# A change to a kernel

A Trainium2 kernel in raw Bass. Each change is traced through the code before it is run; then its result is given, and at the end why.

## The inputs

From the reference program:

~~~python
D_MODEL = 2048
BATCH = 1
SEQ = 256
DEPTH = 1
CHUNK = 64
EPS = 1e-6
ATTN_HEADS = 16
ATTN_KV_HEADS = 2
ATTN_HEAD_DIM = 64
ATTN_GROUP = ATTN_HEADS // ATTN_KV_HEADS
ATTN_WIDTH = ATTN_HEADS * ATTN_HEAD_DIM
ATTN_KV_WIDTH = ATTN_KV_HEADS * ATTN_HEAD_DIM
WINDOW = 128
WINDOW_CHUNKS = WINDOW // CHUNK
HG_WIDTH = D_MODEL - ATTN_WIDTH
HG_EXPAND = 128
HG_HEADS = HG_WIDTH // HG_EXPAND
HG_KEY_DIM = HG_EXPAND
HG_VAL_DIM = HG_WIDTH // HG_HEADS
HG_KEY_WIDTH = HG_HEADS * HG_KEY_DIM
D_MIX = ATTN_WIDTH + HG_WIDTH
D_FF = 5632
CONV_WIDTH = 3
SPLIT_SIZES = (ATTN_WIDTH, ATTN_KV_WIDTH, ATTN_KV_WIDTH, HG_KEY_WIDTH, HG_KEY_WIDTH, HG_WIDTH, HG_WIDTH)
SPLIT_POINTS = tuple(int(s) for s in np.cumsum(SPLIT_SIZES)[:-1])
D_IN_PROJ = int(sum(SPLIT_SIZES))
kernel_name = "hybrid_swa_hgrn2_convffn"
_drawn_inputs = setup_inputs
def setup_inputs(seed: int = 0) -> dict:
    key = jax.random.key(seed)
    ks = jax.random.split(key, 16)
    nrm = jax.random.normal
    return {
        "x": nrm(ks[0], (BATCH, SEQ, D_MODEL), jnp.float32),
        "attn_norm": 1.0 + 0.02 * nrm(ks[1], (DEPTH, D_MODEL), jnp.float32),
        "w_in": nrm(ks[2], (DEPTH, D_MODEL, D_IN_PROJ), jnp.float32) * D_MODEL ** -0.5,
        "q_norm": 1.0 + 0.02 * nrm(ks[3], (DEPTH, ATTN_HEAD_DIM), jnp.float32),
        "k_norm": 1.0 + 0.02 * nrm(ks[4], (DEPTH, ATTN_HEAD_DIM), jnp.float32),
        "attn_sinks": 0.5 * nrm(ks[5], (DEPTH, ATTN_HEADS), jnp.float32),
        "hg_lb_logits": 0.5 * nrm(ks[6], (DEPTH + 1, HG_KEY_WIDTH), jnp.float32),
        "hg_norm": 1.0 + 0.02 * nrm(ks[7], (DEPTH, HG_VAL_DIM), jnp.float32),
        "w_out": nrm(ks[8], (DEPTH, D_MIX, D_MODEL), jnp.float32) * D_MIX ** -0.5,
        "ffn_norm": 1.0 + 0.02 * nrm(ks[9], (DEPTH, D_MODEL), jnp.float32),
        "w_ffn_up": nrm(ks[10], (DEPTH, D_MODEL, 2 * D_FF), jnp.float32) * D_MODEL ** -0.5,
        "ffn_conv_w": nrm(ks[11], (DEPTH, CONV_WIDTH, 2 * D_FF), jnp.float32) * CONV_WIDTH ** -0.5,
        "ffn_conv_b": 0.01 * nrm(ks[12], (DEPTH, 2 * D_FF), jnp.float32),
        "w_ffn_down": nrm(ks[13], (DEPTH, D_FF, D_MODEL), jnp.float32) * D_FF ** -0.5,
    }
def setup_inputs(seed=0):
    import zlib
    import numpy as np
    out = dict(_drawn_inputs(seed))
    spreads = {}
    factors = {'attn_norm': 3.967,
     'q_norm': 8.0,
     'k_norm': 8.0,
     'attn_sinks': 8.0,
     'hg_norm': 6.236,
     'ffn_norm': 11.593,
     'ffn_conv_b': 24.499}
    for name, (base, spread) in spreads.items():
        noise = np.random.default_rng([zlib.crc32(name.encode()), seed]).standard_normal(out[name].shape)
        drawn = base * np.exp(spread * noise) if base else spread * noise
        out[name] = __import__('jax').numpy.asarray(drawn.astype(out[name].dtype))
    for name, factor in factors.items():
        out[name] = (out[name] * factor).astype(out[name].dtype)
    return out
~~~

## The kernel

This version passes the check below. Parts that the changes do not touch are left out, as marked.

~~~python
import concourse.bass as bass
from concourse import mybir
from contextlib import ExitStack
F32 = mybir.dt.float32
F32R = mybir.dt.float32r
I32 = mybir.dt.int32
ACT = mybir.ActivationFunctionType
ALU = mybir.AluOpType
AX = mybir.AxisListType.X
P = 128
D_MODEL, SEQ, CHUNK = 2048, 256, 64
EPS = 1e-6
HEADS, KV_HEADS, HEAD_DIM = 16, 2, 64
HG_HEADS, HG_DIM = 8, 128
D_FF, CONV = 5632, 3
KT = D_MODEL // P
KT_FF = D_FF // P
TT = SEQ // P
RING = 4
HALF_UNIT = 512
FREE = 1
BANK_PAIRS = 2
GC = 256
GT = 512
# ... lines 25 to 37 left out
UP_GROUPS = D_FF // GC
OUT_GROUPS = D_MODEL // GT
COLUMN_TILES = [slice(0, HALF), slice(HALF, P)]
NARROW_TILES = [slice(k, k + NARROW) for k in range(0, P, NARROW)]
CHUNKS = KT // 4
Q_F0 = 1 + Q_GROUPS
QUADS_OUT = KT // 8
# ... lines 45 to 51 stand in the diff
KEYS = 2 * P
PENALTIES = 12
FAR = -1e34
ROW = P * 4
EXP_MAX = 2.0 ** 62
FORGET_MIN = 2.0 ** -63
def hybrid_layer(nc, x, attn_norm, w_in, q_norm, k_norm, sinks, lb_logits, hg_norm, w_out,
                 ffn_norm, w_up, conv_w, conv_b, w_down, out):
    ctx = ExitStack()
    with ctx:
        def sb(name, shape, dt=F32):
            return ctx.enter_context(nc.sbuf_tensor(name, shape, dt))
        def sem(name):
            return ctx.enter_context(nc.semaphore(name))
        def align_next(name):
            start = nc.sbuf_base + -nc.sbuf_base % 32
            if start % ROW:
                sb(name, [P, (-start % ROW) // 4])
# ... lines 70 to 75 stand in the diff
        ident = sb("ident", [P, P])
        head_mean = sb("head_mean", [P, P])
        all_mean = sb("all_mean", [P, P])
        neg_sink = sb("neg_sink", [P, HEADS])
        sink = sb("sink", [P, HEADS])
        eps = sb("eps", [P, 1])
        rows = sb("rows", [P, 1 + 1 + CONV, P])
        N_SMALL = 2 * HG_HEADS + 3 + 2 * KT
# ... lines 84 to 104 left out
        def region(name, size):
            align_next("ahead_of_" + name)
            sb(name, [P, size // 4])
            return [nc.sbuf_base - size, nc.sbuf_base]
        def sb_at(place, name, shape, dt=F32):
            size = 4
            for n in shape[1:]:
                size *= n
            start = place[0]
            place[0] += size
            place[0] += -place[0] % ROW
            assert place[0] <= place[1], name
            return nc.alloc_sbuf_tensor_at(name, shape, dt, offset=start)
        small = region("small_region", 8448)
        place = list(small)
# ... lines 120 to 123 left out
        place = list(small)
        U = sb_at(place, "U", [P, 2, SEQ + 2])
        C = sb_at(place, "C", [P, 2, 2, SEQ])
        large = region("large_region", KT_FF * 2 * SEQ * 4)
        place = list(large)
# ... lines 129 to 149 left out
        penalty = sb_at(ahead_of_e, "penalty", [P, PENALTIES, KEYS])
        place = list(setup_place)
        apart = sb_at(place, "apart", [P, KEYS])
        place = [large[0] + KT // 2 * 2 * SEQ * 4, large[0] + KT * 2 * SEQ * 4]
        kz = sb_at(place, "kz", [P, KV_HEADS * 2, SEQ])
        vt = sb_at(place, "vt", [P, 3, P])
        QN = sb_at(place, "QN", [P, 2, SEQ])
        PR = sb_at(place, "PR", [P, 4, KEYS])
        top = sb_at(place, "top", [P, 4, TT])
        place = list(setup_place)
        PT = sb_at(place, "PT", [P, 2, 2, 2, 2, P])
        exp_sink = sb("exp_sink", [P, 2, TT, 4])
        den = sb("den", [P, 2, TT, 4])
        place = list(shared)
# ... lines 164 to 169 stand in the diff
        units_split = sem("units_split")
        units_used = sem("units_used")
        groups_evacuated = sem("groups_evacuated")
        x_loaded = [sem(f"x_loaded{t}") for t in range(TT)]
        second_gains_loaded = sem("second_gains_loaded")
        gains_loaded, small_loaded, conv_loaded = sem("gains_loaded"), sem("small_loaded"), sem("conv_loaded")
        ident_made, banks_cleared, mean_cleared, all_mean_made = (
            sem("ident_made"), sem("banks_cleared"), sem("mean_cleared"), sem("all_mean_made"))
        pool_done, masks_made, cols_made, params_made = (
            sem("pool_done"), sem("masks_made"), sem("cols_made"), sem("params_made"))
        setup_step, mask_step, dist_made = sem("setup_step"), sem("mask_step"), sem("dist_made")
        param_step, param_exp = sem("param_step"), sem("param_exp")
        rows_transposed, xk_cleared = sem("rows_transposed"), sem("xk_cleared")
        w_in_taken = sem("w_in_taken")
        half_hi, half_split = sem("half_hi"), sem("half_split")
        penalties_made, q_eps_from = sem("penalties_made"), sem("q_eps_from")
        x_squared, x_summed, x_rms, x_rs, row_spread, row_made = (
            sem("x_squared"), sem("x_summed"), sem("x_rms"), sem("x_rs"),
            sem("row_spread"), sem("row_made"))
        x_transposed, h_hi, h_lo, u_summed = (
            sem("x_transposed"), sem("h_hi"), sem("h_lo"), sem("u_summed"))
        att_squared, att_mean, att_ln, att_rs, k_normed = (
            sem("att_squared"), sem("att_mean"), sem("att_ln"), sem("att_rs"), sem("k_normed"))
        kz_made, v_transposed, vt_made = (
            sem("kz_made"), sem("v_transposed"), sem("vt_made"))
        scores_made, biased, max_made, top_made = (
            sem("scores_made"), sem("biased"), sem("max_made"), sem("top_made"))
        exp_made, p_transposed, pt_made, pv_made = (
            sem("exp_made"), sem("p_transposed"), sem("pt_made"), sem("pv_made"))
        sink_made, den_summed, den_inverted, p_scaled = (
            sem("sink_made"), sem("den_summed"), sem("den_inverted"), sem("p_scaled"))
        att_hi, att_lo = sem("att_hi"), sem("att_lo")
        sg_clamped, sg_exp, sg_ln, sg_made = (
            sem("sg_clamped"), sem("sg_exp"), sem("sg_ln"), sem("sg_made"))
        forget_scaled, forget_made, log_made, k_made, sum_made = (
            sem("forget_scaled"), sem("forget_made"), sem("log_made"), sem("k_made"), sem("sum_made"))
        exponents_made, decays_made, silu_q, q_scaled, silu_g = (
            sem("exponents_made"), sem("decays_made"), sem("silu_q"), sem("q_scaled"), sem("silu_g"))
        centre_made = sem("centre_made")
        halves_copied, halves_added = sem("halves_copied"), sem("halves_added")
        v_made, levels_made, st_written, st_turn, st_made, negated = (
            sem("v_made"), sem("levels_made"), sem("st_written"), sem("st_turn"), sem("st_made"),
            sem("negated"))
        o_made, o_squared, o_ln, o_rs = sem("o_made"), sem("o_squared"), sem("o_ln"), sem("o_rs")
        o_gated, o_turned, hg_hi, hg_lo = sem("o_gated"), sem("o_turned"), sem("hg_hi"), sem("hg_lo")
# ... lines 215 to 222 stand in the diff
        w_out_v = w_out.rearrange("(k p) n -> p k n", p=P)
        w_up_v = w_up.rearrange("(k p) n -> p k n", p=P)
        w_down_v = w_down.rearrange("(k p) n -> p k n", p=P)
        x_v = x.rearrange("(t p) n -> p t n", p=P)
        out_v = out.rearrange("(t p) n -> p t n", p=P)
        def pair_of(group):
            b = 2 * ((group + 1) % BANK_PAIRS)
            return bank[b], bank[b + 1]
        bank_x = [bank[4], bank[5], bank[6], bank[7], bank[1], bank[2], bank[3], bank[4]]
        X_BANKS = 7
        bank_rows = bank[5]
        bank_s, bank_p = bank[2:4], bank[4:6]
        low_banks, high_banks = [bank[0], bank[6]], [bank[1], bank[7]]
# ... lines 236 to 243 left out
        bank_scores = [bank[2:4], bank[4:6]]
        bank_o = bank[4]
        IG_QUADS = [Q_F0 + 4 * j + c for j in range(PAIRS) for c in (2, 3)]
        OF_I, OF_G = slice(0, GC), slice(GC, 2 * GC)
        CROSS, WITHIN = slice(P, 2 * P), 2 * P
        def loads_until(quad):
            if isinstance(quad, int):
                return quad + 1 + sum(q <= quad for q in IG_QUADS)
# ... lines 252 to 257 stand in the diff
        block = ctx.enter_context(nc.Block())
        @block.sync
        def _(sp):
            def load_unit(quad, i, view, row, rows_n, col, cols_n):
                sp.wait_ge(units_split, quad * RING + i + 1)
                sp.dma_start(raw[:, i, :].rearrange("p (k n) -> p k n", k=rows_n),
                             view[:, row:row + rows_n, bass.ds(col, cols_n)]).then_inc(loaded[i], 16)
            def load_channels(quad, view, col):
                for i in range(RING):
                    load_unit(quad, i, view, 4 * i, 4, col, GC)
            for t in range(TT):
                sp.dma_start(xt[:, t, :], x_v[:, t, :]).then_inc(x_loaded[t], 16)
# ... lines 270 to 272 left out
            for i in range(2):
                c = slice(i * HEAD_DIM, (i + 1) * HEAD_DIM)
                sp.dma_start(rows[Q_GAIN:Q_GAIN + 1, 0, c], q_norm).then_inc(small_loaded, 16)
                sp.dma_start(rows[K_GAIN:K_GAIN + 1, 0, c], k_norm).then_inc(small_loaded, 16)
            sp.dma_start(rows[HG_GAIN:HG_GAIN + 1, 0, :], hg_norm).then_inc(small_loaded, 16)
# ... lines 278 to 283 left out
            sp.dma_start(sink[:, :], sinks.broadcast_to([P, HEADS])).then_inc(conv_loaded, 16)
            with sp.Fori(0, Q_GROUPS) as g:
                load_channels(g + 1, w_in_v, g * GC + COL_Q)
            def load_i_and_g(quad, j):
                for u in range(2 * RING):
                    q, i = quad + u // RING, u % RING
                    sp.wait_ge(units_split, q * RING + i + 1)
                    for k in range(2):
                        sp.dma_start(raw[:, i, k * GT:(k + 1) * GT].rearrange("p (a n) -> p a n", a=2),
                                     w_ig_v[:, 2 * u + k, :, bass.ds(j * GC, GC)]).then_inc(loaded[i], 16)
            load_channels(Q_F0, w_in_v, COL_HF)
            load_channels(Q_F0 + 1, w_in_v, COL_HQ)
            with sp.Fori(0, PAIRS - 1) as j:
                load_i_and_g(j * 4 + Q_F0 + 2, j)
                load_channels(j * 4 + Q_F0 + 4, w_in_v, j * GC + COL_HF + GC)
                load_channels(j * 4 + Q_F0 + 5, w_in_v, j * GC + COL_HQ + GC)
            load_i_and_g(Q_OUT - 2, PAIRS - 1)
            with sp.Fori(0, OUT_GROUPS) as n:
                for c in range(QUADS_OUT):
                    for i in range(RING):
                        load_unit(n * QUADS_OUT + Q_OUT + c, i, w_out_v, 8 * c + 2 * i, 2, n * GT, GT)
# ... lines 305 to 315 stand in the diff
            pool.sem_inc(units_used, RING)
            pool.sem_inc(groups_evacuated, BANK_PAIRS)
            for s in (st_made, ab_made):
                pool.sem_inc(s, FREE)
            pool.memset(ident[:, :], 0.0).then_inc(setup_step, 1)
            pool.wait_ge(setup_step, 1)
            pool.affine_select(out=ident[:, :], in_=ident[:, :], compare_op=ALU.not_equal, fill=1.0,
# ... lines 323 to 359 left out
        def _(act):
# ... lines 361 to 365 left out
            def make_hi(quad, i):
                act.wait_ge(loaded[i], loads_until(quad) * 16)
                act.wait_ge(units_used, quad * RING + i + 1)
                act.copy(w_hi[:, i, :], raw[:, i, :]).then_inc(units_hi, 1)
# ... lines 370 to 394 left out
            act.wait_ge(loaded[0], loads_until(0) * 16)
            act.copy(w_hi[:, 0, 0:HALF_UNIT], raw[:, 0, 0:HALF_UNIT]).then_inc(half_hi, 1)
            act.copy(w_hi[:, 0, HALF_UNIT:], raw[:, 0, HALF_UNIT:]).then_inc(units_hi, 1)
# ... lines 398 to 418 left out
            def spread_row(n):
                act.wait_ge(row_spread, n + 1)
                act.copy(x_rms_row[:, :], bank[6][:, 0:SEQ]).then_inc(row_made, 1)
# ... lines 422 to 441 left out
            act.copy(vt[:, :, :].rearrange("p t c -> p (t c)"), bank_p[0][:, 0:3 * P]).then_inc(vt_made, 1)
            make_hi(2, 1)
            make_hi(2, 2)
            def copy_halves(quad, n, banks):
                act.wait_ge(units_used, (quad + 2) * RING)
# ... lines 447 to 452 left out
                for b in range(2):
                    act.copy(RS[:, b * SEQ:(b + 1) * SEQ], banks[b][:, SEQ:2 * SEQ]).then_inc(halves_copied, 1)
# ... lines 455 to 498 left out
            def sigmoid_exp(taken, src):
                act.wait_ge(w_in_taken, taken)
                act.activation(SG[:, :], src, ACT.Exp, scale=-1.0).then_inc(sg_exp, 1)
# ... lines 502 to 511 left out
            def q_slot(j, quad, attention_ends=False):
# ... lines 513 to 518 left out
                for h in range(2):
                    act.activation(FE[:, h, :], SG[:, h * SEQ:(h + 1) * SEQ], ACT.Identity,
                                   scale=one_lb[:, bass.ds(j * 2 + h, 1)],
                                   bias=lb[:, bass.ds(j * 2 + h, 1)]).then_inc(forget_scaled, 1)
# ... lines 523 to 555 left out
            def f_slot_of_next(j, quad, last=False):
                act.wait_ge(units_used, (quad + 1) * RING)
# ... lines 558 to 593 left out
            def second_norm(n):
                act.wait_ge(groups_evacuated, G_OUT + n + 1 + BANK_PAIRS)
# ... lines 596 to 620 left out
            def last_tap(n, ab, g):
                act.wait_ge(groups_evacuated, n + BANK_PAIRS + G_UP + 1)
                for c in range(2):
                    col = g * 2 + ab * (N_CONV // 2) + c
                    act.activation(C[:, ab, c, :], U[:, c, 2:SEQ + 2], ACT.Identity,
                                   scale=cols[:, bass.ds(col + conv_col(2), 1)],
                                   bias=cols[:, bass.ds(col + C_BIAS, 1)]).then_inc(tap2, 1)
# ... lines 628 to 637 left out
            def b_work(g, quad):
# ... lines 639 to 641 left out
                make_hi(quad, 2)
                act.wait_ge(ab_made, g + 1 + FREE)
                act.copy(gated[:, bass.ds(g * 2, 2), 0:SEQ], C[:, 1, :, :]).then_inc(gated_hi, 1)
                make_hi(quad, 3)
            with act.Fori(0, UP_GROUPS - 1) as g:
                a_work(g, g * 2 + Q_UP + 2)
# ... lines 648 to 668 stand in the diff
                dve.wait_ge(units_hi, quad * RING + i + 1)
                dve.tensor_tensor(w_lo[:, i, :], raw[:, i, :], w_hi[:, i, :].bitcast(F32), ALU.subtract)\
                    .then_inc(units_split, 1)
            def evacuate(group, n, units, dst):
                dve.wait_ge(units_used, units + RING)
                b0, b1 = pair_of(group)
                dve.tensor_reduce(dst[:, 0, :], b0[:, :].rearrange("p (h t) -> p t h", h=2), AX, ALU.add)
                dve.tensor_reduce(dst[:, 1, :], b1[:, :].rearrange("p (h t) -> p t h", h=2), AX, ALU.add)\
                    .then_inc(u_summed, 1)
                dve.wait_ge(u_summed, n + 1)
                dve.tensor_tensor(dst, dst, x_rms_row[:, :].rearrange("p (c t) -> p c t", c=1)
                                  .broadcast_to([P, 2, SEQ]), ALU.mult).then_inc(groups_evacuated, 1)
# ... lines 681 to 700 left out
            def take(quad, src, dst):
                dve.wait_ge(units_used, (quad + 2) * RING)
# ... lines 703 to 705 left out
            def take_halves(n, banks, dst):
                add_halves(n, banks, dst).then_inc(halves_added, 1)
# ... lines 708 to 726 left out
            dve.tensor_copy(cols[:, 0:KT], bank[0][:, 0:KT]).then_inc(cols_made, 1)
# ... lines 728 to 730 left out
            dve.tensor_tensor(w_lo[:, 0, 0:HALF_UNIT], raw[:, 0, 0:HALF_UNIT], w_hi[:, 0, 0:HALF_UNIT].bitcast(F32),
                              ALU.subtract).then_inc(half_split, 1)
            dve.wait_ge(units_hi, 1)
            dve.tensor_tensor(w_lo[:, 0, HALF_UNIT:], raw[:, 0, HALF_UNIT:], w_hi[:, 0, HALF_UNIT:].bitcast(F32),
                              ALU.subtract).then_inc(units_split, 1)
# ... lines 736 to 742 left out
            first, second = slice(0, CHUNK), slice(CHUNK, P)
            later = apart[first, P:KEYS]
            dve.tensor_scalar(later, far[first], float(CHUNK), None, ALU.add).then_inc(dist_made, 1)
# ... lines 746 to 750 left out
            dve.memset(dist[first, CHUNK:P], FAR).then_inc(dist_made, 1)
# ... lines 752 to 758 left out
            dve.tensor_reduce(ss[:, :], ss_part[:, :, 0:2], AX, ALU.add).then_inc(q_eps_from, 1)
            dve.wait_ge(q_eps_from, 1)
            dve.tensor_scalar(q_eps[:, :], ss[:, :], EPS / D_MODEL, EPS * EPS, ALU.mult, ALU.add).then_inc(x_summed, 1)
# ... lines 762 to 769 left out
            dve.tensor_tensor(lb_t[:, 2, :], l1, lb_t[:, 0, :], ALU.subtract).then_inc(param_step, 1)
            dve.wait_ge(param_exp, 1)
            dve.tensor_tensor(lb_t[:, 3, :], lb_t[:, 1, :], lb_t[:, 2, :], ALU.add).then_inc(param_step, 1)
# ... lines 773 to 777 left out
            dve.tensor_scalar(one_lb[:, :], lb[:, :], -1.0, 1.0, ALU.mult, ALU.add).then_inc(params_made, 1)
# ... lines 779 to 797 left out
            def bias_and_max(g, pair):
                first = g * 4 + 2 * pair
# ... lines 800 to 813 left out
                dve.wait_ge(biased, first + 2)
                if g:
                    dve.wait_ge(sink_made, first - 2)
# ... lines 817 to 892 left out
            def q_slot(j, quad, attention_ends=False):
# ... lines 894 to 929 left out
                dve.scalar_tensor_tensor(QB[:, :].rearrange("p (n w) -> p n w", w=BLOCK), in_blocks, 2.0,
                                         centre.broadcast_to([P, 2 * SEQ // BLOCK, BLOCK]),
                                         ALU.mult, ALU.subtract).then_inc(exponents_made, 1)
# ... lines 933 to 955 left out
            def gather_scores(j, h):
# ... lines 957 to 966 left out
                for l, w in enumerate(MASKED_LEVELS):
# ... lines 968 to 970 left out
                    dve.sem_inc(st_turn, 1)
# ... lines 972 to 977 left out
                dve.sem_inc(st_turn, 1)
# ... lines 979 to 1019 left out
            def add_to_x(group, units, n):
                dve.wait_ge(units_used, units + RING)
                c = bass.ds(n * GT, GT)
                for t in range(TT):
                    last = dve.tensor_tensor(xt[:, t, c], xt[:, t, c], pair_of(group)[t][:, :], ALU.add)
                last.then_inc(groups_evacuated, 1)
# ... lines 1026 to 1042 left out
            dve.wait_ge(x_squared, 2 * TT + TT * OUT_GROUPS)
            dve.tensor_reduce(ss[:, :], ss_part[:, :, :], AX, ALU.add).then_inc(x_summed, 1)
# ... lines 1045 to 1047 left out
            def taps(n, ab, g, quad):
                dst = U[:, :, 2:SEQ + 2]
                evacuate(G_UP + ab, n, (n + Q_UP + 1) * RING, dst)
                make_lo(quad, 0)
                for tap, before, after in ((1, tap2, tap1), (0, tap1, tap0)):
                    for c in range(2):
                        col = g * 2 + ab * (N_CONV // 2) + c + conv_col(tap)
                        dve.wait_ge(before, n * 2 + c + 1)
                        dve.scalar_tensor_tensor(C[:, ab, c, :], U[:, c, tap:tap + SEQ],
                                                 cols[:, bass.ds(col, 1)], C[:, ab, c, :],
                                                 ALU.mult, ALU.add).then_inc(after, 1)
# ... lines 1059 to 1063 left out
            def b_work(g, quad):
# ... lines 1065 to 1072 left out
                dve.tensor_tensor(gated[:, bass.ds(g * 2, 2), SEQ:2 * SEQ], C[:, 1, :, :],
                                  gated[:, bass.ds(g * 2, 2), 0:SEQ].bitcast(F32), ALU.subtract)\
                    .then_inc(gated_lo, 1)
                make_lo(quad, 3)
            with dve.Fori(0, UP_GROUPS - 1) as g:
                a_work(g, g * 2 + Q_UP + 2)
# ... lines 1079 to 1098 stand in the diff
                return pe.transpose(dst, src, ident[0:n, 0:n])
            def keep_busy(times):
                for _ in range(times):
                    pe.matmul(bank[7][:, 0:P], all_mean[:, :], all_mean[:, :], start=True, stop=True)
            def turn_x(n, t):
                for i in range(2):
                    last = transpose(bank_x[n][:, i * SEQ + t * P:i * SEQ + (t + 1) * P],
                                     xt[:, t, (2 * n + i) * P:(2 * n + i + 1) * P])
                if t == TT - 1:
                    last.then_inc(x_transposed, 1)
            def second_norm(n):
                pe.wait_ge(groups_evacuated, G_OUT + n + 1 + BANK_PAIRS)
# ... lines 1111 to 1117 left out
            def unit_channels(quad, i, banks, in_the_middle=None):
                pe.wait_ge(units_split, quad * RING + i + 1 + RING)
# ... lines 1120 to 1141 left out
                last.then_inc(units_used, 1)
            def k_tile_w_in(i, tile, k, dst):
                x_hi, x_lo = hs[:, tile, 0:SEQ], hs[:, tile, SEQ:2 * SEQ]
                for b in range(2):
                    c = slice(k * GC + b * P, k * GC + (b + 1) * P)
                    o = dst[:, b * SEQ:(b + 1) * SEQ]
                    pe.matmul(o, w_hi[:, i, c], x_hi, start=(tile == 0 and b == 0), stop=False,
                              skip_group_check=True)
                    pe.matmul(o, w_hi[:, i, c], x_lo, start=False, stop=False, skip_group_check=True)
                    last = pe.matmul(o, w_lo[:, i, c], x_hi, start=False, stop=(tile == KT - 1),
                                     skip_group_check=True)
                return last
            def unit_w_in(quad, i, dst):
                pe.wait_ge(units_split, quad * RING + i + 1 + RING)
# ... lines 1156 to 1162 stand in the diff
                    for k in range(2):
                        hi, lo = w_hi[:, i, k * GT:(k + 1) * GT], w_lo[:, i, k * GT:(k + 1) * GT]
                        x_hi = src[:, k0 + k, t * P:(t + 1) * P]
                        x_lo = src[:, k0 + k, SEQ + t * P:SEQ + (t + 1) * P]
# ... lines 1167 to 1174 stand in the diff
            pe.wait_ge(ident_made, 1)
            pe.wait_ge(banks_cleared, 1)
            pe.wait_ge(gains_loaded, 16)
            transpose(bank[0][:, 0:KT], rows[0:KT, 0, :], KT).then_inc(rows_transposed, 1)
            keep_busy(3)
            pe.wait_ge(x_loaded[0], 16)
# ... lines 1181 to 1185 left out
            def first_unit(i):
                for k in range(4):
                    if k == 0:
# ... lines 1189 to 1191 left out
                        else:
                            pe.wait_ge(units_split, i + 1 + RING)
                    if k == 2:
                        pe.wait_ge(h_lo, 2 * i + 2)
                        if i == 0:
                            pe.wait_ge(units_split, 1 + RING)
                    last = k_tile_w_in(i, 4 * i + k, k, bank[0])
                last.then_inc(units_used, 1)
# ... lines 1200 to 1287 left out
            def attention(g, quad):
                dst = banks_att[quad]
# ... lines 1290 to 1307 left out
            def unit_i_and_g(quad, i, j, u):
                pe.wait_ge(units_split, quad * RING + i + 1 + RING)
                for t in range(TT):
                    for k in range(2):
                        hi, lo = w_hi[:, i, k * GT:(k + 1) * GT], w_lo[:, i, k * GT:(k + 1) * GT]
                        x_hi = hs[:, 2 * u + k, t * P:(t + 1) * P]
                        x_lo = hs[:, 2 * u + k, SEQ + t * P:SEQ + (t + 1) * P]
# ... lines 1315 to 1318 left out
                last.then_inc(units_used, 1)
# ... lines 1320 to 1413 left out
            for n in range(OUT_GROUPS):
                pe.wait_ge(groups_evacuated, G_OUT + n + 1)
                for u in range(KT // 2):
                    if n == 0 and 2 * u >= KT // 2:
                        pe.wait_ge(hg_lo, u - KT // 4 + 1)
# ... lines 1419 to 1425 left out
            def turn_last():
                second_norm(OUT_GROUPS - 1)
            pe.wait_ge(groups_evacuated, G_UP + 1)
            for i in range(RING):
                pe.wait_ge(h_lo, (CHUNKS + i + 1) * TT)
                unit_channels(Q_UP, i, pair_of(G_UP), turn_last if i == 1 else None)
            pe.wait_ge(groups_evacuated, G_UP + 2)
            for i in range(RING):
                unit_channels(Q_UP + 1, i, pair_of(G_UP + 1))
                if i == 0:
                    spread_rms(1)
            with pe.Fori(1, UP_GROUPS) as g:
                for ab in range(2):
# ... lines 1439 to 1453 stand in the diff
def kernel(**inputs):
    import numpy as _np
    import concourse.bacc as _bacc
    from concourse import mybir as _mybir
    from concourse.bass_utils import run_bass_kernel_spmd as _run
    nc = _bacc.Bacc("TRN2", target_bir_lowering=False, num_devices=1)
# ... lines 1460 to 1471 left out
~~~

## The check

Each version is built for the chip and then run in the instruction-level simulator with its race detector on. The run must end, and the outputs must be finite and agree with the reference within bounds. A version can fail by a data race, a semaphore race, a deadlock, NaN or inf, wrong values, a read of memory that it has not written, or a refusal by the build. The simulator fills memory that was never written with NaN and refuses most reads of bytes that still belong to an earlier tile.

## Change 1, to the kernel above

~~~diff
--- before.py
+++ after.py
@@ -45,7 +45,10 @@
 Q_OUT = Q_F0 + 4 * PAIRS
 Q_UP = Q_OUT + QUADS_OUT * OUT_GROUPS
 Q_DOWN = Q_UP + 2 * UP_GROUPS
-DOWN_UNITS = KT_FF // 2
+QUADRUPLES = KT_FF // 2
+COLUMN_PAIRS = OUT_GROUPS // 2
+SEVEN_PRODUCTS = list(range(6, 20, 2))
+SEVENS = len(SEVEN_PRODUCTS)
 G_OUT = 0
 G_UP = G_OUT + OUT_GROUPS
 G_DOWN = G_UP + 2 * UP_GROUPS
@@ -70,6 +73,7 @@
         align_next("ahead_of_tiles")
         xt = sb("xt", [P, TT, D_MODEL])
         hs = sb("hs", [P, KT, 2 * SEQ], F32R)
+        hs_region = [nc.sbuf_base - KT * 2 * SEQ * 4, nc.sbuf_base]
         raw = sb("raw", [P, RING, 1024])
         w_hi = sb("w_hi", [P, RING, 1024], F32R)
         w_lo = sb("w_lo", [P, RING, 1024], F32R)
@@ -164,6 +168,23 @@
         squares = sb_at(place, "squares", [P, TT, D_MODEL])
         place = list(large)
         gated = sb_at(place, "gated", [P, KT_FF, 2 * SEQ], F32R)
+        place = list(small)
+        t_hi = sb_at(place, "t_hi", [P, 4, GT], F32R)
+        place = list(small)
+        whole = sb_at(place, "whole", [P, 2, 4, P])
+        sums = sb_at(place, "sums", [P, 2, 4, P])
+        place = list(hs_region)
+        s_hi = sb_at(place, "s_hi", [P, SEVENS, 4, P], F32R)
+        s_lo = sb_at(place, "s_lo", [P, SEVENS, 4, P], F32R)
+        t13_place = list(place)
+        t13 = sb_at(place, "t13", [P, 2, GT])
+        t13_lo = sb_at(t13_place, "t13_lo", [P, 2, GT], F32R)
+        t24_place = region("t24_region", 2 * GT * 4)
+        place = list(t24_place)
+        t24 = sb_at(place, "t24", [P, 2, GT])
+        place = list(t24_place)
+        t24_lo = sb_at(place, "t24_lo", [P, 2, GT], F32R)
+        partial = rows[:, 0:4, :].rearrange("p a b -> p (a b)")
         bank = [ctx.enter_context(nc.psum_tensor(f"bank{i}", [P, 512], F32)) for i in range(8)]
         loaded = [sem(f"loaded{i}") for i in range(RING)]
         units_hi = sem("units_hi")
@@ -215,8 +236,14 @@
         u_cleared, tap2, tap1, tap0 = sem("u_cleared"), sem("tap2"), sem("tap1"), sem("tap0")
         silu_a, ab_made, gated_hi, gated_lo = (
             sem("silu_a"), sem("ab_made"), sem("gated_hi"), sem("gated_lo"))
-        first_tile_done = sem("first_tile_done")
-        last_added = sem("last_added")
+        summed_step, s_made, s_rounded, s_split = (
+            sem("summed_step"), sem("s_made"), sem("s_rounded"), sem("s_split"))
+        plain_split, t2_made, t4_made = sem("plain_split"), sem("t2_made"), sem("t4_made")
+        t13_made, t13_hi, t24_hi, t13_split, t24_split, t_used = (
+            sem("t13_made"), sem("t13_hi"), sem("t24_hi"), sem("t13_split"), sem("t24_split"), sem("t_used"))
+        partial_copied, partial_step, q5_added, merged = (
+            sem("partial_copied"), sem("partial_step"), sem("q5_added"), sem("merged"))
+        bank_done, out_added = sem("bank_done"), sem("out_added")
         stored = sem("stored")
         w_in_v = w_in.rearrange("(k p) n -> p k n", p=P)
         w_ig_v = w_in[:, COL_HI:COL_HG + HG_HEADS * HG_DIM].rearrange("(k p) (a n) -> p k a n", p=P, a=2)
@@ -252,6 +279,26 @@
             return quad + 1 + len(IG_QUADS)
         def level_columns(l):
             return l // 4, (l % 4) * P
+        def is_seven(kp):
+            return kp in SEVEN_PRODUCTS
+        def seven_of(pair, kp):
+            return pair * SEVENS + SEVEN_PRODUCTS.index(kp)
+        def first_unit_of(pair, kp):
+            return Q_DOWN * RING + 2 * (pair * QUADRUPLES + kp)
+        sums_of = [[bank[4], bank[5], bank[6], bank[7]], [bank[0], bank[1], bank[2], bank[3]]]
+        def bank_c(pair, t, b):
+            return sums_of[pair][2 * t + b]
+        def bank_p1(pair):
+            return sums_of[1 - pair][0]
+        def bank_q5(pair):
+            return sums_of[1 - pair][1]
+        def bank_p6(pair):
+            return sums_of[1 - pair][2]
+        def bank_p7(pair):
+            return sums_of[1 - pair][3]
+        def out_columns(pair, b):
+            return slice((2 * pair + b) * GT, (2 * pair + b + 1) * GT)
+        LAST_BANKS = [(b, t) for b in range(2) for t in range(TT)]
         def halves(ap, width):
             v = ap.rearrange("p (n two w) -> p n two w", two=2, w=width)
             return v[:, :, 0, :], v[:, :, 1, :]
@@ -305,11 +352,11 @@
             with sp.Fori(0, UP_GROUPS) as g:
                 load_channels(g * 2 + Q_UP, w_up_v, g * GC)
                 load_channels(g * 2 + Q_UP + 1, w_up_v, g * GC + D_FF)
-            with sp.Fori(0, OUT_GROUPS // 2) as m:
-                for v in range(2 * DOWN_UNITS):
-                    n, u = divmod(v, DOWN_UNITS)
-                    load_unit(m * (2 * DOWN_UNITS // RING) + Q_DOWN + v // RING, v % RING,
-                              w_down_v, 2 * u, 2, m * (2 * GT) + n * GT, GT)
+            for pair in range(COLUMN_PAIRS):
+                for kp in range(QUADRUPLES):
+                    for r in range(2):
+                        unit = first_unit_of(pair, kp) + r
+                        load_unit(unit // RING, unit % RING, w_down_v, 2 * kp + r, 1, pair * 2 * GT, 2 * GT)
         @block.gpsimd
         def _(pool):
             pool.sem_inc(units_split, RING)
@@ -648,21 +695,56 @@
                 b_work(g, g * 2 + Q_UP + 3)
             a_work(UP_GROUPS - 1, Q_DOWN)
             b_work(UP_GROUPS - 1, Q_DOWN + 1)
-            def store(n):
-                act.wait_ge(groups_evacuated, n + BANK_PAIRS + G_DOWN + 1)
-                act.dma_start(out_v[:, :, bass.ds(n * GT, GT)], xt[:, :, bass.ds(n * GT, GT)])\
-                    .then_inc(stored, 16)
-            for n in range(OUT_GROUPS):
-                for u in range(n * DOWN_UNITS, (n + 1) * DOWN_UNITS):
-                    if u >= 2 * RING:
-                        make_hi(Q_DOWN + u // RING, u % RING)
-                    if n and u == n * DOWN_UNITS + 2 * RING:
-                        store(n - 1)
-            c = slice((OUT_GROUPS - 1) * GT, OUT_GROUPS * GT)
-            for t in range(TT):
-                act.wait_ge(last_added, t + 1)
+            def hi_of_four(pair, kp):
+                for r in range(2):
+                    unit = first_unit_of(pair, kp) + r
+                    make_hi(unit // RING, unit % RING)
+            def hi_of_sums(c):
+                act.wait_ge(s_made, c + 1)
+                n = min(2, SEVENS - 2 * c)
+                act.copy(s_hi[:, 2 * c:2 * c + n, :, :], sums[:, 0:n, :, :]).then_inc(s_rounded, 1)
+            def hi_of_plain(pair, kp):
+                unit, s = first_unit_of(pair, kp), seven_of(pair, kp)
+                i = unit % RING
+                act.wait_ge(loaded[i], loads_until(unit // RING) * 16)
+                act.wait_ge(loaded[i + 1], loads_until(unit // RING) * 16)
+                act.wait_ge(units_used, unit + 2)
+                act.copy(w_hi[:, i:i + 2, :].rearrange("p k n -> p (k n)")[:, GT:4 * GT],
+                         raw[:, i:i + 2, :].rearrange("p k n -> p (k n)")[:, GT:4 * GT]).then_inc(units_hi, 2)
+            def hi_of_summed(pair, kp):
+                s = seven_of(pair, kp)
+                act.wait_ge(t13_made, s + 1)
+                act.copy(t_hi[:, 0:2, :], t13[:, :, :]).then_inc(t13_hi, 1)
+                act.wait_ge(t4_made, s + 1)
+                act.copy(t_hi[:, 2:4, :], t24[:, :, :]).then_inc(t24_hi, 1)
+            def copy_partial(pair):
+                act.wait_ge(t_used, (pair + 1) * SEVENS)
+                act.copy(partial, bank_p1(pair)[:, :]).then_inc(partial_copied, 1)
+            def hi_of(pair, kp):
+                if is_seven(kp):
+                    hi_of_plain(pair, kp)
+                    hi_of_summed(pair, kp)
+                else:
+                    hi_of_four(pair, kp)
+            for pair in range(COLUMN_PAIRS):
+                for kp in range(QUADRUPLES):
+                    if pair == 0 and kp < 4:
+                        if kp:
+                            hi_of_sums(kp - 1)
+                        continue
+                    hi_of(pair, kp)
+                    if pair == 0 and kp == 4:
+                        hi_of_sums(3)
+                    if kp == QUADRUPLES - 2:
+                        copy_partial(pair)
+                    if pair == 1 and kp == 2:
+                        act.wait_ge(out_added, 4)
+                        act.dma_start(out_v[:, :, 0:2 * GT], xt[:, :, 0:2 * GT]).then_inc(stored, 16)
+            for n, (b, t) in enumerate(LAST_BANKS):
+                c = out_columns(1, b)
+                act.wait_ge(out_added, 4 + n + 1)
                 act.dma_start(out_v[:, t, c], xt[:, t, c]).then_inc(stored, 16)
-            act.wait_ge(stored, 16 * (OUT_GROUPS - 1 + TT))
+            act.wait_ge(stored, 16 * (1 + len(LAST_BANKS)))
         @block.vector
         def _(dve):
             def make_lo(quad, i):
@@ -1079,20 +1161,111 @@
                 b_work(g, g * 2 + Q_UP + 3)
             a_work(UP_GROUPS - 1, Q_DOWN)
             b_work(UP_GROUPS - 1, Q_DOWN + 1)
-            for n in range(OUT_GROUPS):
-                for u in range(n * DOWN_UNITS, (n + 1) * DOWN_UNITS):
-                    if u >= 2 * RING:
-                        make_lo(Q_DOWN + u // RING, u % RING)
-                    if n and u == n * DOWN_UNITS + RING - 1:
-                        add_to_x(G_DOWN + n - 1, Q_DOWN * RING + n * DOWN_UNITS, n - 1)
-            c = slice((OUT_GROUPS - 1) * GT, OUT_GROUPS * GT)
-            for t in range(TT):
-                if t == 0:
-                    dve.wait_ge(first_tile_done, OUT_GROUPS)
+            def lo_of_four(pair, kp):
+                for r in range(2):
+                    unit = first_unit_of(pair, kp) + r
+                    make_lo(unit // RING, unit % RING)
+            def sums_of_activations(c):
+                n = min(2, SEVENS - 2 * c)
+                first = 2 * SEVEN_PRODUCTS[2 * c]
+                of_pairs = gated[:, first:first + 4 * n, :].bitcast(F32).rearrange("p (a k) n -> p a k n", k=4)
+                blocks = whole[:, 0:n, :, :]
+                if c:
+                    dve.wait_ge(s_rounded, c)
+                dve.wait_ge(gated_lo, UP_GROUPS)
+                dve.tensor_tensor(blocks.rearrange("p a (k t) m -> p a k (t m)", k=2),
+                                  of_pairs[:, :, 0:2, 0:SEQ], of_pairs[:, :, 0:2, SEQ:2 * SEQ], ALU.add)\
+                    .then_inc(summed_step, 1)
+                dve.wait_ge(summed_step, 3 * c + 1)
+                dve.tensor_tensor(sums[:, 0:n, 0:2, :], blocks[:, :, 0:2, :],
+                                  blocks.rearrange("p a (k t) m -> p a k t m", k=2)[:, :, :, 1, :], ALU.subtract)\
+                    .then_inc(summed_step, 1)
+                dve.wait_ge(summed_step, 3 * c + 2)
+                dve.tensor_tensor(sums[:, 0:n, 2, :], sums[:, 0:n, 1, :], blocks[:, :, 0, :], ALU.subtract)\
+                    .then_inc(summed_step, 1)
+                dve.wait_ge(summed_step, 3 * c + 3)
+                dve.tensor_tensor(sums[:, 0:n, 3, :], sums[:, 0:n, 2, :], blocks[:, :, 2, :], ALU.add)\
+                    .then_inc(s_made, 1)
+            def lo_of_sums(c):
+                n = min(2, SEVENS - 2 * c)
+                dve.wait_ge(s_rounded, c + 1)
+                dve.tensor_tensor(s_lo[:, 2 * c:2 * c + n, :, :], sums[:, 0:n, :, :],
+                                  s_hi[:, 2 * c:2 * c + n, :, :].bitcast(F32), ALU.subtract).then_inc(s_split, 1)
+            def lo_of_seven(pair, kp):
+                unit, s = first_unit_of(pair, kp), seven_of(pair, kp)
+                i = unit % RING
+                quadruple = raw[:, i:i + 2, :].rearrange("p k n -> p (k n)").rearrange("p (b n) -> p b n", b=4)
+                plain = slice(GT, 4 * GT)
+                dve.wait_ge(units_hi, unit + 2)
+                dve.tensor_tensor(w_lo[:, i:i + 2, :].rearrange("p k n -> p (k n)")[:, plain],
+                                  raw[:, i:i + 2, :].rearrange("p k n -> p (k n)")[:, plain],
+                                  w_hi[:, i:i + 2, :].rearrange("p k n -> p (k n)")[:, plain].bitcast(F32),
+                                  ALU.subtract).then_inc(plain_split, 1)
+                dve.wait_ge(loaded[i], loads_until(unit // RING) * 16)
+                dve.wait_ge(loaded[i + 1], loads_until(unit // RING) * 16)
+                dve.wait_ge(t_used, s)
+                dve.tensor_tensor(t13[:, :, :], quadruple[:, 1:3, :],
+                                  quadruple[:, 0:1, :].broadcast_to([P, 2, GT]), ALU.add).then_inc(t13_made, 1)
+                dve.wait_ge(t13_made, s + 1)
+                dve.sem_inc(units_split, 1)
+                dve.tensor_tensor(t24[:, 0, :], t13[:, 0, :], quadruple[:, 2, :], ALU.add).then_inc(t2_made, 1)
+                dve.wait_ge(t2_made, s + 1)
+                dve.tensor_tensor(t24[:, 1, :], t24[:, 0, :], quadruple[:, 3, :], ALU.add).then_inc(t4_made, 1)
+                dve.wait_ge(t13_hi, s + 1)
+                dve.tensor_tensor(t13_lo[:, :, :], t13[:, :, :], t_hi[:, 0:2, :].bitcast(F32), ALU.subtract)\
+                    .then_inc(t13_split, 1)
+                dve.wait_ge(t4_made, s + 1)
+                dve.sem_inc(units_split, 1)
+                dve.wait_ge(t24_hi, s + 1)
+                dve.tensor_tensor(t24_lo[:, :, :], t24[:, :, :], t_hi[:, 2:4, :].bitcast(F32), ALU.subtract)\
+                    .then_inc(t24_split, 1)
+            def lo_of(pair, kp):
+                if is_seven(kp):
+                    lo_of_seven(pair, kp)
                 else:
-                    dve.wait_ge(units_used, Q_DOWN * RING + OUT_GROUPS * DOWN_UNITS + RING)
-                dve.tensor_tensor(xt[:, t, c], xt[:, t, c], pair_of(G_DOWN + OUT_GROUPS - 1)[t][:, :], ALU.add)\
-                    .then_inc(last_added, 1)
+                    lo_of_four(pair, kp)
+            def merge(pair):
+                c0, c1 = out_columns(pair, 0), out_columns(pair, 1)
+                dve.wait_ge(t_used, (pair + 1) * SEVENS)
+                dve.tensor_tensor(xt[:, 0, c0], xt[:, 0, c0], bank_q5(pair)[:, :], ALU.add).then_inc(q5_added, 1)
+                dve.wait_ge(partial_copied, pair + 1)
+                dve.tensor_tensor(partial, partial, bank_p6(pair)[:, :], ALU.add).then_inc(partial_step, 1)
+                dve.tensor_tensor(xt[:, 1, c0], xt[:, 1, c0], bank_q5(pair)[:, :], ALU.add).then_inc(q5_added, 1)
+                dve.tensor_tensor(xt[:, 0, c1], xt[:, 0, c1], bank_p1(pair)[:, :], ALU.add)
+                dve.wait_ge(partial_step, pair * 2 + 1)
+                dve.wait_ge(q5_added, pair * 2 + 1)
+                dve.tensor_tensor(xt[:, 0, c0], xt[:, 0, c0], partial, ALU.subtract)
+                dve.tensor_tensor(partial, partial, bank_p7(pair)[:, :], ALU.add).then_inc(partial_step, 1)
+                dve.wait_ge(partial_step, pair * 2 + 2)
+                dve.wait_ge(q5_added, pair * 2 + 2)
+                dve.tensor_tensor(xt[:, 1, c1], xt[:, 1, c1], partial, ALU.add)
+                dve.tensor_tensor(xt[:, 1, c0], xt[:, 1, c0], partial, ALU.subtract).then_inc(merged, 1)
+            def add_last(pair):
+                dve.wait_ge(merged, pair + 1)
+                for n, (b, t) in enumerate(LAST_BANKS):
+                    c = out_columns(pair, b)
+                    if n < len(LAST_BANKS) - 1:
+                        dve.wait_ge(bank_done, pair * (len(LAST_BANKS) - 1) + n + 1)
+                    else:
+                        dve.wait_ge(units_used, first_unit_of(pair, QUADRUPLES - 1) + 2 + RING)
+                    dve.tensor_tensor(xt[:, t, c], xt[:, t, c], bank_c(pair, t, b)[:, :], ALU.add)\
+                        .then_inc(out_added, 1)
+            for pair in range(COLUMN_PAIRS):
+                for kp in range(QUADRUPLES):
+                    if pair == 0 and kp < 4:
+                        if kp:
+                            sums_of_activations(kp - 1)
+                            lo_of_sums(kp - 1)
+                        continue
+                    lo_of(pair, kp)
+                    if pair == 0 and kp == 4:
+                        sums_of_activations(3)
+                        lo_of_sums(3)
+                    if kp == QUADRUPLES - 2:
+                        merge(pair)
+                    if pair == 1 and kp == 0:
+                        add_last(0)
+            add_last(1)
         @block.tensor
         def _(pe):
             def transpose(dst, src, n=P):
@@ -1156,7 +1329,7 @@
                 for k in range(4):
                     last = k_tile_w_in(i, 4 * i + k, k, dst)
                 last.then_inc(units_used, 1)
-            def unit_tokens(quad, i, group, src, k0, k_all, signal_first_tile=False):
+            def unit_tokens(quad, i, group, src, k0, k_all):
                 pe.wait_ge(units_split, quad * RING + i + 1 + RING)
                 banks = pair_of(group)
                 for t in range(TT):
@@ -1167,8 +1340,6 @@
                         pe.matmul(banks[t][:, :], x_hi, hi, start=(k0 + k == 0), stop=False)
                         pe.matmul(banks[t][:, :], x_hi, lo, start=False, stop=False)
                         last = pe.matmul(banks[t][:, :], x_lo, hi, start=False, stop=(k0 + k == k_all - 1))
-                    if t == 0 and signal_first_tile:
-                        last.then_inc(first_tile_done, 1)
                 last.then_inc(units_used, 1)
             pe.wait_ge(all_mean_made, 1)
             keep_busy(10)
@@ -1439,15 +1610,59 @@
                     pe.wait_ge(groups_evacuated, g * 2 + ab + G_UP + 1)
                     for i in range(RING):
                         unit_channels(g * 2 + ab + Q_UP, i, pair_of(G_UP + ab))
-            with pe.Fori(0, OUT_GROUPS // 2) as m:
-                for v in range(2 * DOWN_UNITS):
-                    n, u = divmod(v, DOWN_UNITS)
-                    if u == 0:
-                        pe.wait_ge(groups_evacuated, m * 2 + n + G_DOWN + 1)
-                    if v == DOWN_UNITS - 1:
+            def three(dst, x_hi, x_lo, hi, lo, start, stop):
+                pe.matmul(dst[:, :], x_hi, hi, start=start, stop=False)
+                pe.matmul(dst[:, :], x_hi, lo, start=False, stop=False)
+                return pe.matmul(dst[:, :], x_lo, hi, start=False, stop=stop)
+            def of_gated(tile, t):
+                return (gated[:, tile, t * P:(t + 1) * P], gated[:, tile, SEQ + t * P:SEQ + (t + 1) * P])
+            def four(pair, kp):
+                for r in range(2):
+                    unit = first_unit_of(pair, kp) + r
+                    i = unit % RING
+                    pe.wait_ge(units_split, unit + 1 + RING)
+                    for b in range(2):
+                        c = slice(b * GT, (b + 1) * GT)
+                        for t in range(TT):
+                            last = three(bank_c(pair, t, b), *of_gated(2 * kp + r, t), w_hi[:, i, c], w_lo[:, i, c],
+                                         kp == 0 and r == 0, kp == QUADRUPLES - 1 and r == 1)
+                            if kp == QUADRUPLES - 1 and r == 1 and (b, t) != LAST_BANKS[-1]:
+                                last.then_inc(bank_done, 1)
+                    last.then_inc(units_used, 1)
+            def seven(pair, kp):
+                unit, s = first_unit_of(pair, kp), seven_of(pair, kp)
+                i, n = unit % RING, SEVEN_PRODUCTS.index(kp)
+                c0, c1 = slice(0, GT), slice(GT, 2 * GT)
+                first, final = n == 0, n == SEVENS - 1
+                sum_3, sum_1, sum_2, minus_sum_4 = [(s_hi[:, n, m, :], s_lo[:, n, m, :]) for m in range(4)]
+                pe.wait_ge(plain_split, s + 1)
+                three(bank_p1(pair), *of_gated(2 * kp, 0), w_hi[:, i, c1], w_lo[:, i, c1], first, final)\
+                    .then_inc(units_used, 1)
+                three(bank_c(pair, 0, 1), *of_gated(2 * kp + 1, 0), w_hi[:, i + 1, c1], w_lo[:, i + 1, c1], False, False)
+                pe.wait_ge(s_split, n // 2 + 1)
+                three(bank_c(pair, 0, 0), *minus_sum_4, w_hi[:, i + 1, c0], w_lo[:, i + 1, c0], False, False)\
+                    .then_inc(units_used, 1)
+                pe.wait_ge(t13_split, s + 1)
+                three(bank_q5(pair), *sum_1, t_hi[:, 0, :], t13_lo[:, 0, :], first, final)
+                three(bank_p7(pair), *sum_3, t_hi[:, 1, :], t13_lo[:, 1, :], first, final)
+                pe.wait_ge(t24_split, s + 1)
+                three(bank_p6(pair), *sum_2, t_hi[:, 2, :], t24_lo[:, 0, :], first, final)
+                three(bank_c(pair, 1, 1), *of_gated(2 * kp + 1, 1), t_hi[:, 3, :], t24_lo[:, 1, :], False, False)\
+                    .then_inc(t_used, 1)
+            for pair in range(COLUMN_PAIRS):
+                for kp in range(QUADRUPLES):
+                    if pair == 0 and kp == SEVEN_PRODUCTS[0]:
+                        pe.wait_ge(groups_evacuated, G_DOWN + BANK_PAIRS)
+                    if pair == 0 and kp == QUADRUPLES - 1:
                         pe.wait_ge(gated_lo, UP_GROUPS)
-                    unit_tokens(m * (2 * DOWN_UNITS // RING) + Q_DOWN + v // RING, v % RING,
-                                G_DOWN + n, gated, 2 * u, KT_FF, signal_first_tile=(u == DOWN_UNITS - 1))
+                    if pair == 1 and kp == 0:
+                        pe.wait_ge(merged, 1)
+                    if pair == 1 and kp == SEVEN_PRODUCTS[0]:
+                        pe.wait_ge(out_added, 4)
+                    if is_seven(kp):
+                        seven(pair, kp)
+                    else:
+                        four(pair, kp)
 _INS = ["x", "attn_norm", "w_in", "q_norm", "k_norm", "attn_sinks", "hg_lb_logits", "hg_norm", "w_out",
         "ffn_norm", "w_ffn_up", "ffn_conv_w", "ffn_conv_b", "w_ffn_down"]
 _LAYER = {"w_in", "w_out", "w_ffn_up", "ffn_conv_w", "w_ffn_down"}
~~~

### Trace

1. Hunks in order.
- Constants: DOWN_UNITS goes; QUADRUPLES=22, COLUMN_PAIRS=2, SEVEN_PRODUCTS=6,8,…,18, SEVENS=7.
- Memory: hs_region; t_hi, whole and sums over small; s_hi, s_lo, t13/t13_lo over hs; a new 4096-byte t24 region; partial over rows.
- Semaphores: about twenty new, two removed.
- Helpers: bank maps, unit numbers, LAST_BANKS.
- sync: one weight row of 1024 columns per unit.
- scalar: rounding of units, sums and T; copy_partial; stores.
- vector: activation sums, weight sums, merge, add_last.
- tensor: `four` and `seven` replace unit_tokens in the down projection.

2. Space of the overlays. hs is 16·512·4 = 32768 bytes. s_hi and s_lo take 7·4·128·4 = 14336 each, and t13 takes 4096: 32768 exactly, all multiples of ROW, so the assert holds. small has 8448; t_hi is 8192, and whole+sums is 4096+4096. t24 adds 4096 bytes, under 5 KiB; with lines 84 to 104 left out no total can be formed.

3. Algebra. Is the seven-product identity right? Blocks of `whole` are 2k+t: A11, A21, A12, A22. sums: m0=A11−A21, m1=A21−A22, m2=m1−A11=X, m3=X+A12. The weight blocks are B11, B12 (slot i), B21, B22 (slot i+1). t13 = B11+B12, B11+B21; t24 = B11+B12+B21, then all four. Top left: (X+A12)B21 + Q5 − P1 − P6 = (X+A12)B21 + A11·B11 − X·B21 = A11B11+A12B21. Top right: A12B22+P1. P1+P6+P7 = (A21−A22)B12 − A22(B11+B21); adding A22·(all four) leaves A21B12+A22B22. Q5 minus that sum is A21B11+A22B21. All four blocks come out. `merge` applies those signs: Q5 into both c0 blocks, P1 into xt[0,c1], P1+P6 subtracted from xt[0,c0], P1+P6+P7 added at (1,c1) and subtracted at (1,c0).

4. Activation indices. Chunk c=0: first=12, tiles 12..19, k=4, 0:2 taken: tiles 12,13 and 16,17, that is kp 6 and 8. c=3: n=1, first=36, tiles 36..39 of 44, taken 36,37 = kp 18. Shapes are [P,n,2,256] on both sides. `summed_step` gets three per chunk and is waited at 3c+1..3c+3. Each read of a fresh result has its wait.

5. Are small and hs still in use when rewritten? `dve.wait_ge(gated_lo, UP_GROUPS)` precedes the write of whole. gated_lo reads what the ACT copy of C made, so U and C are finished. The last evacuate waits units_used, so the PE has read hs. s_hi is written after s_made, t13 later still. For reuse of sums, chunk c waits s_rounded c, and lo_of_sums is earlier on the vector queue than the add whose `summed_step` 3c+1 is waited for before sums is rewritten. t_hi over sums is written by ACT only after t13_made 1, issued by DVE after lo_of_sums(3). The Trainium skill states that the vector queue is strict FIFO and an instruction starts after the pipe empties. Closed.

6. Unit counting, kp=6 pair 0: units 12,13 past Q_DOWN, slots 0,1. Even kp always gives i=0 (pair 1 shifts by 44), so i+1=1 is in range. hi_of_plain waits units_used at unit+2, which with the initial 4 means unit−3 is finished: both slots free. It adds 2 to units_hi; lo_of_seven waits unit+2. Does the first `dve.sem_inc(units_split, 1)` free slot 0 too soon? t13 reads blocks 0,1 (slot 0) and 2; it follows the wait on t13_made, and the plain subtract precedes t13 in order. t24 reads only blocks 2 and 3, slot 1, released after t4_made. ACT's raw read was covered by units_hi. Closed.

7. An engine instruction with `.then_inc(units_hi, 2)`: the Trainium skill's summary lists compute semaphores as stepping by 1. Printed code has `sem_inc` by RING but no engine step of 2. This stays a small build risk, not shown to be refused.

8. PE `seven`: plain_split s+1 guards w_hi and w_lo. units_used rises after P1 (slot i unused afterwards) and after the third product (slot i+1 unused afterwards). t13_split and t24_split imply t13_hi and t24_hi, so t_hi is ready. `dve.wait_ge(t_used, s)` holds new T values until the seventh product of s−1. t13_lo and t24_lo rewrite their source in place after ACT's copy is counted. Cycle? DVE computes t24 before waiting t13_hi; ACT needs t13_made then t4_made; PE needs neither of them to wait for its own s. No cycle. In chunks 0..3, DVE and ACT alternate s_made and s_rounded in the same kp order.

9. Banks. Pair 0 accumulates in 4..7 from kp=0, with P, Q in 0..3 from kp=6 after groups_evacuated 50 (2+4+44): every up evacuation is past. Earlier uses of banks 4..7 precede the down projection by h_lo and the row copy; part of that is left out. gated tiles up to 41 precede the Q_DOWN make_lo in DVE order, and kp=21 waits gated_lo 22. Start flags: kp=0 r=0 for every C bank, n=0 for the four others, one bank per group, so no group's zero region touches another.

10. Merge at kp=20: t_used 7 means kp=18 is done; PE writes 4..7 meanwhile. ACT reads bank 0 while DVE reads bank 1; DVE touches P1 only after partial_copied. partial_step and q5_added are waited at pair·2+1 and +2. PE pair 1 waits merged 1 before overwriting 0..3. ACT's second partial copy needs t_used 14, which implies merged 1.

11. add_last(0) runs after lo_of(1,0): bank_done 1,2,3 in (b,t) order, then units_used for unit 43 +RING. PE waits out_added 4 before kp=6 of pair 1 starts banks 4..7. Pair 1: bank_done 4..6. Stores: columns 0:1024 after out_added 4; then four with 5..8; final wait 16·5=80. DVE writes only columns 1024: afterwards.

12. partial lies on rows; copy_partial fills all 512 columns before a read. rows was consumed in setup. Operand checks: one PSUM input per vector instruction, none on GpSimd, moving width 512.

13. Forecast: no fault follows from the lines. The riskiest access is the early release of raw slot i, closed by the t13_made wait; residual doubt lies in the step of 2 and the unformed space total. A pass is forecast.

Verdict before the run: it passes the check (chance of passing: 83 in 100).

### Result

The version passed the check. It also gave the right result on a Trainium2 chip.

## Why change 1 passed

A near version failed with a data race:

~~~text
PsumBankConflict: PSUM bank conflict (core 0): Activation READ(bank0) and the earlier DVE READ(bank0) both use PSUM bank 0, partitions 0-31, and nothing orders them: the earlier instruction is DVE instruction #1169 and engine Activation is only synchronized with DVE instructions through #1164.
Prior Instruction I-3538 : DVE TensorTensor wait:S[t_used]>=7 out=[dt.float32@xt_set+512:[[4096, 128], [1, 512]]] in=[dt.float32@xt_set+512:[[4096, 128], [1, 512]], dt.float32@bank0_set:[[512, 128], [1, 512]]] op=AluOpType.add 
[cut]
~~~

From that version to this one:

~~~diff
--- before.py
+++ after.py
@@ -1228,9 +1228,9 @@
                 c0, c1 = out_columns(pair, 0), out_columns(pair, 1)
                 dve.wait_ge(t_used, (pair + 1) * SEVENS)
-                dve.tensor_tensor(xt[:, 0, c1], xt[:, 0, c1], bank_p1(pair)[:, :], ALU.add)
                 dve.tensor_tensor(xt[:, 0, c0], xt[:, 0, c0], bank_q5(pair)[:, :], ALU.add).then_inc(q5_added, 1)
                 dve.wait_ge(partial_copied, pair + 1)
                 dve.tensor_tensor(partial, partial, bank_p6(pair)[:, :], ALU.add).then_inc(partial_step, 1)
                 dve.tensor_tensor(xt[:, 1, c0], xt[:, 1, c0], bank_q5(pair)[:, :], ALU.add).then_inc(q5_added, 1)
+                dve.tensor_tensor(xt[:, 0, c1], xt[:, 0, c1], bank_p1(pair)[:, :], ALU.add)
                 dve.wait_ge(partial_step, pair * 2 + 1)
                 dve.wait_ge(q5_added, pair * 2 + 1)
~~~

The near version broke in `merge`. ACT's `act.copy(partial, bank_p1(pair)[:, :])` and DVE's `xt[:, 0, c1]` add both read `bank_p1(pair)`, which is bank 0 for pair 0, and both engines are released by the same `t_used` count of 7.

In the passing version DVE first adds `bank_q5(pair)`, bank 1. It then executes `dve.wait_ge(partial_copied, pair + 1)`, and only after that, further down its in-order queue, reads bank 0. ACT raises `partial_copied` when its copy completes, so the two reads of bank 0 are ordered.

The near version placed the bank 0 add straight after the `t_used` wait, ahead of the `partial_copied` wait. Its message names exactly that pair: an Activation read and an earlier DVE TensorTensor read with `wait:S[t_used]>=7`, both on bank 0, with nothing ordering them.

The rule is that two engines may not touch one PSUM bank in the same quadrant at once, reads against reads included. The message applies it, and the Trainium skill's PSUM page says the same for ScalarE and VectorE reads. That page reports a hardware error and mostly wrong read data, so the near version would likely be harmed on a chip (not run).

The trace in hindsight. The forecast was right. Step 10 decided it: "DVE touches P1 only after partial_copied" is the order the near version lacked.

Step 5 is false in "an instruction starts after the pipe empties": the Trainium skill adds that a next Vector instruction that is not held starts earlier. What closes the reuse of sums by `t_hi` is the strict queue order with `t13_made`, raised on completion of a later DVE instruction than `lo_of_sums(3)`.

The other counts recompute: 32768 bytes in hs, 50 evacuations, units 12 and 13, `stored` at 80, and the seven-product algebra.

The result settles the doubts of steps 2 and 7: the space fits, and the build takes the increment of 2. The earlier bank uses in step 9 and the setup use of `rows` in step 12 rested partly on left-out lines.

To carry over. When a change makes ScalarE copy a PSUM bank that VectorE also reads, check that a completion wait separates the two reads; a shared wait on the producing matmuls releases both engines together and orders neither against the other.
